# A change to a kernel

A Trainium2 kernel in raw Bass. Each change is traced through the code before it is run; then its result is given, and at the end why.

## The inputs

From the reference program:

~~~python
D_MODEL = 2048
BATCH = 1
SEQ = 256
DEPTH = 1
HEAD_DIM = 128
MIX_WIDTH = D_MODEL
NSA_HEADS = MIX_WIDTH // 2 // HEAD_DIM
NSA_KV_GROUPS = 2
NSA_HPG = NSA_HEADS // NSA_KV_GROUPS
MOBA_HEADS = MIX_WIDTH // 2 // HEAD_DIM
CMP_LEN = 32
CMP_STRIDE = 16
CMP_HIDDEN = HEAD_DIM
SEL_LEN = 64
SEL_TOPK = 16
WINDOW = 512
MOBA_BLOCK = 256
MOBA_TOPK = 3
D_FF = 4 * D_MODEL
ROPE_THETA = 10000.0
EPS = 1e-6
NSA_Q_CHUNK = 64
MOBA_Q_CHUNK = 16
NSA_Q_W = NSA_HEADS * HEAD_DIM
NSA_KV_W = NSA_KV_GROUPS * HEAD_DIM
NSA_GATE_W = 3 * NSA_HEADS
MOBA_W = MOBA_HEADS * HEAD_DIM
IN_WIDTHS = (NSA_Q_W,) + (NSA_KV_W,) * 6 + (NSA_GATE_W, MOBA_W, MOBA_W, MOBA_W)
IN_COLS = sum(IN_WIDTHS)
CHUNK = 64
Q_BLOCK = 128
SB_HEAD_DIM = 128
SB_WIDTH = D_MODEL // 4
SB_HEADS = SB_WIDTH // SB_HEAD_DIM
FOX_HEAD_DIM = 128
FOX_WIDTH = D_MODEL // 4
FOX_HEADS = FOX_WIDTH // FOX_HEAD_DIM
RWKV_HEAD_DIM = 64
RWKV_WIDTH = D_MODEL // 2
RWKV_HEADS = RWKV_WIDTH // RWKV_HEAD_DIM
DECAY_LORA = 64
def setup_inputs(seed=0):
    out = dict(first_inputs(seed))
    for name, value in second_inputs(seed + 1).items():
        if name != "x":
            out[name + "_2"] = value
    return out
def setup_inputs(seed=0):
    import zlib
    import numpy as np
    out = dict(_drawn_inputs(seed))
    spreads = {}
    factors = {'pre_norm_mix': 2.926,
     'cmp_k_pos': 8.0,
     'pre_norm_ffn': 2.689,
     'post_norm_ffn': 2.793,
     'rwkv_a0_2': 2.833,
     'rwkv_k_k_2': 47.485,
     'rwkv_ln_w_2': 2.933,
     'rwkv_ln_b_2': 32.023,
     'cmp_v_pos': 8.0}
    for name, (base, spread) in spreads.items():
        noise = np.random.default_rng([zlib.crc32(name.encode()), seed]).standard_normal(out[name].shape)
        drawn = base * np.exp(spread * noise) if base else spread * noise
        out[name] = __import__('jax').numpy.asarray(drawn.astype(out[name].dtype))
    for name, factor in factors.items():
        out[name] = (out[name] * factor).astype(out[name].dtype)
    return out
~~~

## The kernel

This version passes the check below. Parts that the changes do not touch are left out, as marked.

~~~python
from contextlib import ExitStack
import numpy as np
import concourse.bass as bass
from concourse import mybir
F32 = mybir.dt.float32
F32R = mybir.dt.float32r
ACT = mybir.ActivationFunctionType
ALU = mybir.AluOpType
AX = mybir.AxisListType
P = 128
D = 2048
T = 256
KT = D // P
TT = T // P
DH = 128
D_FF = 4 * D
# ... lines 17 to 20 left out
STEP_K = 4
GC = 512
GT = GC // P
RAW, SPLIT = 4, 2
FRONT = 3
CMP_LEN, CMP_STRIDE = 32, 16
NCMP = (T - CMP_LEN) // CMP_STRIDE + 1
NSA_H, GROUPS = 8, 2
QN, KC, VC, VS, VW, KS, KW, QM, KM, VM = 0, 8, 10, 12, 14, 16, 18, 20, 24, 28
MHALF = 12
PROJ1 = 44
GATES = 3 * NSA_H
# ... lines 33 to 51 left out
        self.at, self.flat, self.columns = {}, flat, columns
        t = lin = g = 0
        for name, groups, spg in layers:
# ... lines 55 to 63 left out
        L = self.at[name]
        return L["groups"] if name in self.flat else max(2, RAW // L["spg"])
    def block(self, name, r, s):
        before = self.columns.get(name, ())
        return r * self.at[name]["spg"] + s + sum(before[:r]) + (min(s, before[r]) if r < len(before) else 0)
def first_consts():
    pos = np.arange(T, dtype=np.float32)
# ... lines 71 to 89 left out
    before = same & (i[:, None] < i[None, :])
# ... lines 91 to 97 left out
def build_program(nc, a):
    layers = [("front", FRONT, 4), ("w_in", PROJ1 // GT - FRONT, 4), ("w_o", 4, 4),
              ("up_0", 8, 4), ("down_0", 4, 8), ("up_1", 8, 4), ("down_1", 4, 8),
              ("w_in2", PROJ2 // GT, 4), ("gates2", 12, 4), ("branch", 4, 4), ("w_out2", 4, 4),
              ("up2_0", 8, 4), ("down2_0", 4, 8), ("up2_1", 8, 4), ("down2_1", 4, 8)]
    WIN_ADA = [(0, 1, 0, 1), (2, 3, 1, 4)] + [(1, 1, 1, 1)] * 6
    WO_ADA = [(0, 0, 0, 0), (1, 1, 1, 1), (1, 1, 1, 1), (2, 1, 1, 0)]
    UP_ADA = (0, 4, 4, 4, 4, 0, 0, 0)
    L = Layers(layers, ("front", "w_in", "w_o", "up_0"), {"up_0": UP_ADA})
    NFRONT, NWIN, NWO = 32, 36, 12
# ... lines 108 to 116 stand in the diff
    w_up2, w_down2 = matrix(a["w_mlp_up_2"]), matrix(a["w_mlp_down_2"])
    weights = {"w_o": (matrix(a["w_o"]), 0, 0), "up_0": (w_up, 0, 0), "up_1": (w_up, 0, D_FF // 2),
               "down_0": (w_down, 0, 0), "down_1": (w_down, HT, 0),
               "w_in2": (matrix(a["w_in_2"]), 0, 0), "gates2": (matrix(a["w_gates_2"]), 0, 0),
               "w_out2": (matrix(a["w_out_2"]), 0, 0), "up2_0": (w_up2, 0, 0), "up2_1": (w_up2, 0, D_FF // 2),
               "down2_0": (w_down2, 0, 0), "down2_1": (w_down2, HT, 0)}
    top = [16512]
    def at(name, shape, dt, offset):
        return nc.alloc_sbuf_tensor_at(name, shape, dt, offset=offset)
# ... lines 126 to 136 left out
    raw = new("raw", [P, RAW, STEP_K, GC])
# ... lines 138 to 155 left out
    R0 = 229368 // 32 * 32 - 84 * 1024
    NC1 = 2 * T + 2 * TT * NCMP
    c1 = at("c1", [P, NC1], F32, B0)
# ... lines 159 to 169 left out
    sqo = at("sqo", [P, TT, GC], F32, R0 + 80 * 1024)
# ... lines 171 to 173 left out
    K1 = 1024
    proj = at("proj", [P, PROJ1, T], F32, R0)
    yf = at("yf", [P, 2, GT, T], F32, R0)
    x_f = at("x_f", [P, KT, T], F32, R0 + 52 * K1)
    std = at("std", [P, T], F32, R0 + 68 * K1)
    gwL = at("gwL", [P, KT, GATES], F32R, R0 + 69 * K1)
    ada_acc, ada_acc2 = at("ada_acc", [P, 2, 2, GC], F32, R0 + 76 * K1), at("ada_acc2", [P, 2, 2, GC], F32, B0)
    adas = [at(f"ada{n}", [P, STEP_K, GC], F32, o_)
            for n, o_ in enumerate((*(R0 + (20 + 8 * n) * K1 for n in range(4)), X0, X0 + 8 * K1))]
    assert B0 + 8 * K1 <= R0
    yHa, yLa = at("yHa", [P, 8, T], F32R, R0), at("yLa", [P, 8, T], F32R, R0 + 12 * K1)
    vtokN, vtokM = at("vtokN", [P, 4, TT, P], F32, R0 + 8 * K1), at("vtokM", [P, 8, TT, P], F32, R0 + 44 * K1)
    cw1 = at("cw1", [P, 2, CMP_LEN, P], F32, R0 + 20 * K1)
    xc = at("xc", [P, 2, CMP_LEN, GROUPS * NCMP], F32, R0 + 52 * K1)
    probs0 = at("probs0", [P, 2, 4, P], F32, R0 + 52 * K1)
    probs1 = at("probs1", [P, 2, 4, T], F32, R0 + 56 * K1)
    swap_c = at("swap_c", [P, 2, T], F32, R0 + 60 * K1)
    pT0 = at("pT0", [P, 4, T], F32, R0 + 64 * K1)
    pcT = at("pcT", [NCMP, 4, T], F32, R0 + 64 * K1)
    pT1 = at("pT1", [P, 4, P], F32, R0 + 68 * K1)
    pcmp = at("pcmp", [P, TT, 4, NCMP], F32, R0 + 70 * K1)
    gate = at("gate", [P, TT, GATES], F32, R0 + 71 * K1)
    posk = at("posk", [P, 2, CMP_LEN], F32, R0 + 71 * K1 + 256)
    cw2 = at("cw2", [P, 2, P], F32, R0 + 71 * K1 + 512)
    chid = at("chid", [P, 2, GROUPS * NCMP], F32, R0 + 71 * K1 + 1536)
    kcT = at("kcT", [P, GROUPS * NCMP], F32, R0 + 71 * K1 + 1792)
    vc = at("vc", [NCMP, GROUPS, P], F32, R0 + 73 * K1)
# ... lines 201 to 203 left out
    gw = at("gw", [P, KT, GATES], F32, SW0)
# ... lines 205 to 256 left out
    ps = nc.alloc_psum_tensor("ps", [P, 8, 512], F32)
    def flat(ap):
        return ap.rearrange("p a b -> p (a b)")
# ... lines 260 to 269 left out
    with ExitStack() as ctx:
        def sem(name):
            return ctx.enter_context(nc.semaphore(name))
        raw_in = [sem(f"raw_in{s}") for s in range(RAW)]
        wh_ready, wl_ready, step_done = sem("wh_ready"), sem("wl_ready"), sem("step_done")
        ada_in = [sem(f"ada_in{n}") for n in range(6)]
        ada_sum, ada_rows, mod_out = sem("ada_sum"), sem("ada_rows"), sem("mod_out")
        evacuated, coef_ready = sem("evacuated"), sem("coef_ready")
        consts_in, x_in, c1_in = sem("consts_in"), sem("x_in"), sem("c1_in")
        c_in, csig_ready, x_spill, x_tok_in = sem("c_in"), sem("csig_ready"), sem("x_spill"), sem("x_tok_in")
# ... lines 280 to 286 left out
        dve_chain, act_chain, pool_chain = sem("dve_chain"), sem("act_chain"), sem("pool_chain")
        gw_in, gw_hi, gw_lo, gate_done, gate_ready = (sem(n) for n in ("gw_in", "gw_hi", "gw_lo", "gate_done", "gate_ready"))
        swap_in, rope_cos, roped, pos_in = (sem("swap_c_in"), sem("swap_q_in")), sem("rope_cos"), sem("roped"), sem("pos_in")
        vT_done, vtok_ready = sem("vT_done"), sem("vtok_ready")
        cmp_in, xc_ready, cmp_sum, cmp_sig, cmp_hid, cmp_kv, cmp_ready = (
            sem(n) for n in ("cmp_in", "xc_ready", "cmp_sum", "cmp_sig", "cmp_hid", "cmp_kv", "cmp_ready"))
        scores, masked, exped, weight, probs_ready = (
            sem(n) for n in ("scores", "masked", "exped", "weight", "probs_ready"))
        pT_done, pT_ready, pv_done, oH_ready, oL_ready = (
            sem(n) for n in ("pT_done", "pT_ready", "pv_done", "oH_ready", "oL_ready"))
# ... lines 297 to 357 left out
        def lin(name, i, r, s=0):
            l, U = L[name], L.unroll(name)
            return l["l0"] + r * l["spg"] + s + i * (U * l["spg"])
# ... lines 361 to 383 left out
        def column_of(r):
            return GT * r if r < 2 else 20 + 8 * ((r - 2) % 3) + 4 * ((r - 2) // 3)
        rope_units = [(KC, 2, 3), (KS, 4, 5), (0, 4, 6), (4, 4, 7), (QM, 4, 8), (KM, 4, 9), (QM + MHALF, 4, 11), (KM + MHALF, 4, 12)]
# ... lines 387 to 390 left out
        for name in L.order:
            if name.startswith("up"):
                up_groups_before[name] = L[name]["g0"] - seen_up
                seen_up += L[name]["groups"]
        block = ctx.enter_context(nc.Block())
        @block.sync
        def _(sp):
            sp.dma_start(cvec[:, :], a["c"]).then_inc(c_in, 16)
            sp.dma_start(b_ada[:, :, :], a["b_ada"]).then_inc(consts_in, 16)
            sp.dma_start(common[:, :], a["common"]).then_inc(consts_in, 16)
            sp.dma_start(vecs[:, :, :], a["vecs"]).then_inc(consts_in, 16)
            def ada_block(j):
                if ada_before[j] >= 0:
# ... lines 404 to 445 stand in the diff
                    return
                for r in range(L[name]["groups"]):
                    for s in range(L[name]["spg"]):
                        if L.block(name, r, s) == j - RAW:
                            sp.wait_ge(wl_ready, RAW + lin(name, 0, r, s) + 1)
                        elif s < UP_ADA[r] and L.block(name, r, s) + 1 == j - RAW:
                            sp.wait_ge(ada_sum, STEP_K * (up_ada(r, s)[2] + 1))
            def flat_stream(name):
                w, k0, n0 = weights[name]
                for r in range(L[name]["groups"]):
                    for s in range(L[name]["spg"]):
                        j = L.block(name, r, s)
# ... lines 458 to 472 stand in the diff
            def stream(name):
                l, U = L[name], L.unroll(name)
                w, k0, n0 = weights[name]
                def body(i, r):
                    for s in range(l["spg"]):
                        slot, _ = raw_loads(name, i, r, s)
                        sp.wait_ge(wl_ready, lin(name, i, r, s) + 1)
                        sp.dma_start(raw[:, slot, :, :],
# ... lines 481 to 487 stand in the diff
            sp.wait_ge(ada_sum, STEP_K * 6 * KT)
            sp.dma_start(c2[:, :], a["c2"]).then_inc(c2_in, 16)
            sp.dma_start(rwv[:, :], a["rwv"]).then_inc(c2_in, 16)
            stream("w_in2")
            sp.wait_ge(y_ready, 4 * (XB + 1))
            sp.dma_start(a["out"].rearrange("(p r) t -> p (r t)", p=P), x[:, :, :].rearrange("p a f -> p (a f)")).then_inc(x_out, 16)
# ... lines 494 to 505 left out
            def branch_loads(i, r):
                for s, (w, k) in enumerate(((wa, 0), (wb, 0), (wc, 0), (wc, STEP_K))):
                    slot, _ = raw_loads("branch", i, r, s)
                    sp.wait_ge(wl_ready, lin("branch", i, r, s) + 1)
                    sp.dma_start(raw[:, slot, :, :], w[:, k:k + STEP_K, bass.ds(r * GC + i * (2 * GC), GC)]
                                 ).then_inc(raw_in[slot], 16)
# ... lines 512 to 514 left out
            for c in range(KT // GT):
                sp.wait_ge(outT_ready, c + 1)
                sp.dma_start(matrix(a["out"])[:, GT * c:GT * (c + 1), :], out_f[:, GT * c:GT * (c + 1), :]).then_inc(out_sem, 16)
            sp.wait_ge(out_sem, 16 * (KT // GT))
        @block.scalar
        def _(act):
            act.sem_inc(gstd_ready, 1)
            chain = Chain(act, act_chain)
            def split(name, i, r, s):
                slot, count = raw_loads(name, i, r, s)
                act.wait_ge(raw_in[slot], count)
                act.wait_ge(step_done, lin(name, i, r, s) + 1)
                nc.scalar.activation(wH[:, s % SPLIT if L[name]["spg"] > 1 else r % SPLIT, :, :], raw[:, slot, :, :],
                                     ACT.Copy).then_inc(wh_ready, 1)
# ... lines 529 to 546 left out
            def copy_to(dst, func=ACT.Copy):
                def evac(name, i, r):
                    act.wait_ge(step_done, SPLIT + lin(name, i, r, L[name]["spg"] - 1) + 1)
# ... lines 550 to 552 left out
            def square_relu(name, i, r):
                act.wait_ge(step_done, SPLIT + lin(name, i, r, L[name]["spg"] - 1) + 1)
# ... lines 555 to 560 left out
                nc.scalar.activation(flat(hidH[:, bass.ds(GT * r + i * (GT * L.unroll(name)), GT), :]), hid[:, :],
                                     ACT.Copy).then_inc(hidH_ready, 1)
            def out_tokens(name, i, r):
                act.wait_ge(step_done, SPLIT + lin(name, i, r, L[name]["spg"] - 1) + 1)
                nc.scalar.activation(o[:, :, bass.ds(GC * r + i * (GC * L.unroll(name)), GC)], ps[:, acc(name, r):acc(name, r) + 2, :],
                                     ACT.Copy).then_inc(evacuated, 1)
            def token_squares(name, i, r):
                act.wait_ge(step_done, SPLIT + lin(name, i, r, L[name]["spg"] - 1) + 1)
# ... lines 569 to 578 left out
            def take_rows(m, dst):
                act.wait_ge(rows_done, m + 1)
                nc.scalar.activation(dst[:, :], ps[:, 4:8, :].rearrange("p a b -> p (a b)"), ACT.Copy).then_inc(rows_ready, 1)
# ... lines 582 to 602 left out
            act.wait_ge(x_in, 16)
# ... lines 604 to 608 left out
            for n in range(2 * (KT // GT)):
                t, c = n // (KT // GT), n % (KT // GT)
                act.wait_ge(xT_done, n + 1)
                nc.scalar.activation(x[:, t, c * GC:(c + 1) * GC], ps[:, 5 + 2 * (n % 2), :], ACT.Copy).then_inc(xT_out, 1)
            act.wait_ge(gw_in, 16)
            nc.scalar.activation(gwH[:, :, :], gw[:, :, :], ACT.Copy).then_inc(gw_hi, 1)
            def front_split(c, n):
                l = FRONT * c + n
                act.wait_ge(raw_in[l % RAW], 16 * (l // RAW + 1))
                act.wait_ge(step_done, l + 1)
                nc.scalar.activation(wH[:, l % SPLIT, :, :], raw[:, l % RAW, :, :], ACT.Copy).then_inc(wh_ready, 1)
            for c in range(KT // STEP_K):
                front_split(c, 0)
                act.wait_ge(coef_ready, c + 1)
# ... lines 623 to 630 left out
                nc.scalar.activation(flat(actH[:, GT * c:GT * (c + 1), :]), flat(yf[:, c % 2, :, :]), ACT.Copy).then_inc(h_ready, 1)
                front_split(c, 1)
                front_split(c, 2)
            def front_out(n):
                act.wait_ge(step_done, SPLIT + FRONT * (KT // STEP_K - 1) + n + 1)
                if n == 0:
                    nc.scalar.activation(flat(proj[:, KC:KC + GT, :]), bank2(0), ACT.Copy).then_inc(evacuated, 1)
                    return
                k, v = KS + 2 * (n - 1), VS + 2 * (n - 1)
                nc.scalar.activation(flat(proj[:, k:k + 2, :]), ps[:, 2 * n, :], ACT.Copy)
                nc.scalar.activation(flat(proj[:, v:v + 2, :]), ps[:, 2 * n + 1, :], ACT.Copy).then_inc(evacuated, 1)
            def swap_halves(u):
                tile, n, out = rope_units[u]
                dst = swap_c if u == 0 else swap_q
                act.wait_ge(evacuated, out)
                if u >= 2:
                    act.wait_ge(roped, u)
                for lo, hi in ((0, P // 2), (P // 2, 0)):
# ... lines 649 to 657 stand in the diff
                kind = subs[b][0]
                act.wait_ge(masked, b + 1)
                for t in range(TT):
                    for h in range(4):
                        p = pcmp[:, t, h, :] if kind == "cmp" else (probs0, probs1)[t][:, b % 2, h, :]
                        bias = nmx[:, b % 2, t, h:h + 1]
                        if kind == "cmp":
                            ins = nc.scalar.activation(p, p, ACT.Exp, bias=bias, scale=SCALE)
                        else:
                            ins = nc.scalar.activation(p, p, ACT.Exp, bias=bias, scale=SCALE,
                                                       accum_out=rsum[:, b % 2, t, h:h + 1])
                ins.then_inc(exped, 1)
            def take_pT(b):
                if b:
                    act.wait_ge(pv_done, b)
                if subs[b][0] == "cmp":
                    act.wait_ge(pT_done, 3 * b + 3)
                    nc.scalar.activation(flat(pcT[:, :, :]), flat(ps[0:NCMP, 2:4, :]), ACT.Copy).then_inc(pT_ready, 3)
                    return
                for n, (dst, bank) in enumerate(((pT0[:, :, 0:P], 3), (pT0[:, :, P:T], 2), (pT1[:, :, :], 4))):
                    act.wait_ge(pT_done, 3 * b + n + 1)
                    nc.scalar.activation(dst, ps[:, bank, :].rearrange("p (h n) -> p h n", h=4), ACT.Copy).then_inc(pT_ready, 1)
            def out_high(b):
# ... lines 681 to 683 left out
                nc.scalar.activation(flat(dst), bank2(6), ACT.Copy).then_inc(oH_ready, 1)
            front_out(0)
            split("w_in", 0, 0, 0)
            swap_halves(0)
            front_out(1)
            split("w_in", 0, 0, 1)
# ... lines 690 to 694 left out
            split("w_in", 0, 0, 2)
            split("w_in", 0, 0, 3)
            act.wait_ge(xc_ready, 1)
            v_tokens(0, 3)
            v_tokens(1, 2)
            split("w_in", 0, 1, 0)
            w_in_out(0)
# ... lines 702 to 720 stand in the diff
                split("w_in", 0, r, 1)
                split("w_in", 0, r, 2)
                if subs[b][6]:
                    out_high(b)
                exps(b + 1)
                if r == 5:
                    v_tokens(2, 3)
                split("w_in", 0, r, 3)
                if r == 5:
                    v_tokens(3, 3)
            split("w_o", 0, 0, 0)
            exps(7)
            w_in_out(7)
            take_pT(6)
            split("w_o", 0, 0, 1)
# ... lines 736 to 755 left out
            def rwkv_early(i, ahead, part):
# ... lines 757 to 765 left out
                if part == 1:
                    wait(lora_done, 3, 4)
                    nc.scalar.activation(flat(gg[:, :, :]), ps[:, 5, :], ACT.Copy).then_inc(sig_ready, 1)
# ... lines 769 to 778 left out
            def rwkv_turn(i, more):
# ... lines 780 to 782 left out
                nc.scalar.activation(rtok[:, :, :, :].rearrange("p i j d -> p (i j d)"), ps[:, 4, :], ACT.Copy).then_inc(tok_ready, 1)
# ... lines 784 to 793 left out
                for f, m4 in enumerate(HALVES):
                    wait(x1_done, 2, f + 1)
                    nc.scalar.activation(flat(Xm[:, m4, :]), ps[:, f, :], ACT.Copy).then_inc(x1_ready, 1)
                for v in range(1, len(LEVELS)):
                    for f, m4 in enumerate(HALVES):
                        wait(w1_done, 10, 2 * v - 1 + f)
                        nc.scalar.activation(flat(W1[:, m4, :]), ps[:, f, :], ACT.Copy).then_inc(w1_ready, 1)
                for c in range(TT * 2):
                    wait(rhs_done, 4, c + 1)
                    nc.scalar.activation(rhs[:, :], ps[:, 0, 0:RHEADS * RHEAD], ACT.Copy).then_inc(rhs_ready, 1)
# ... lines 804 to 807 left out
                    nc.scalar.activation(uf[rows, :], ps[rows, 1, 0:RHEADS * RHEAD], ACT.Copy).then_inc(u_ready, 1)
# ... lines 809 to 811 left out
                nc.scalar.activation(flat(yb[:, :, :]), ps[:, 6, :], ACT.Copy).then_inc(yb_ready, 1)
# ... lines 813 to 817 left out
                nc.scalar.activation(flat(yH[:, bass.ds(2 * 4 + i * RJ, RJ), :]), flat(yb[:, :, :]), ACT.Copy).then_inc(ycH_ready, 1)
# ... lines 819 to 829 left out
            for n in range(4):
                act.wait_ge(v2T_done, n + 1)
                nc.scalar.activation(vtok2[:, 2 * n:2 * n + 2, :, :].rearrange("p a t d -> p (a t d)"), ps[:, 4 + n % 2, :],
                                     ACT.Copy).then_inc(v2_ready, 1)
# ... lines 834 to 893 left out
        def _(dve):
# ... lines 895 to 897 left out
            def split(name, i, r, s):
                slot, _ = raw_loads(name, i, r, s)
                l = lin(name, i, r, s)
                b = s % SPLIT if L[name]["spg"] > 1 else r % SPLIT
                dve.wait_ge(wh_ready, l + 1)
                dve.wait_ge(step_done, l + 1)
                nc.vector.tensor_tensor(wL[:, b, :, :], raw[:, slot, :, :], wH[:, b, :, :].bitcast(F32),
                                        ALU.subtract).then_inc(wl_ready, 1)
# ... lines 906 to 1006 left out
            def ada_block(j):
                dve.wait_ge(ada_in[ada_slot[j]], ada_count[j])
                total(j, adas[ada_slot[j]])
# ... lines 1010 to 1029 left out
            def front_coefficients(c):
# ... lines 1031 to 1033 left out
                nc.vector.scalar_tensor_tensor(coef[:, 0, part], mod[:, 1, part], 1.0, vecs[:, 0, part], ALU.add, ALU.mult
                                               ).then_inc(coef_ready, 1)
# ... lines 1036 to 1055 left out
            next_block = [NFRONT]
            def ada_blocks(n):
                for _ in range(n):
                    ada_block(next_block[0])
                    next_block[0] += 1
            def rope(u):
                tile, n, _ = rope_units[u]
                half = swap_c if u == 0 else swap_q
                dve.wait_ge(swap_in[u > 0], 32 * max(u, 1))
                if u == 0:
                    dve.wait_ge(c1_in, 16)
# ... lines 1067 to 1069 left out
            def compress_inputs():
                dve.wait_ge(pos_in, 16)
# ... lines 1072 to 1104 left out
            def weights_of(b):
                kind, q, _, _, gk, _, _ = subs[b]
# ... lines 1107 to 1123 left out
            def out_low(b):
# ... lines 1125 to 1128 left out
                nc.vector.tensor_tensor(flat(dst), bank2(6), flat(high).bitcast(F32), ALU.subtract).then_inc(oL_ready, 1)
            split("w_in", 0, 0, 0)
            rope(0)
            split("w_in", 0, 0, 1)
            compress_inputs()
            rope(1)
            ada_blocks(1)
            split("w_in", 0, 0, 2)
            split("w_in", 0, 0, 3)
            ada_blocks(1)
            split("w_in", 0, 1, 0)
            ada_blocks(2)
            rope(2)
            split("w_in", 0, 1, 1)
# ... lines 1143 to 1157 stand in the diff
                b = r - 2
                split("w_in", 0, r, 0)
                ada_blocks(1)
                split("w_in", 0, r, 1)
                if r in rope_in:
                    rope(rope_in[r])
                ada_blocks(1)
                split("w_in", 0, r, 2)
# ... lines 1166 to 1169 left out
                ada_blocks(1)
                weights_of(b + 1)
                split("w_in", 0, r, 3)
                ada_blocks(1)
# ... lines 1174 to 1200 left out
            def up_totals(i, r, s):
                if s < UP_ADA[r]:
                    slot, count, j = up_ada(r, s)
                    dve.wait_ge(raw_in[slot], count)
# ... lines 1205 to 1515 left out
        def _(pe):
# ... lines 1517 to 1525 left out
            def layer_t(name, xH, xL, arrives=None, rows=None):
                spg = L[name]["spg"]
                pe.wait_ge(evacuated, 2 + L[name]["g0"])
                def body(i, r):
                    pe.wait_ge(evacuated, grp(name, i, r) + 1)
                    peeled = isinstance(i, int) and i == 0 and r == 0
                    for s in range(spg):
                        if arrives and peeled:
                            pe.wait_ge(arrives[0], arrives[1] + s + 1)
                        pe.wait_ge(wl_ready, RAW + lin(name, i, r, s) + 1)
                        b = s % SPLIT
                        for k in range(STEP_K):
                            kk = s * STEP_K + k
                            for t in range(TT):
                                ts = slice(t * P, (t + 1) * P)
                                for j, (v, w) in enumerate(((xH, wH), (xH, wL), (xL, wH))):
                                    ins = nc.tensor.matmul(ps[:, acc(name, r) + t, :], v[:, kk, ts], w[:, b, k, :],
                                                           start=(kk == 0 and j == 0), stop=(kk == STEP_K * spg - 1 and j == 2),
                                                           skip_group_check=True)
# ... lines 1545 to 1559 left out
            def layer(name, xH, xL, arrives=None, turn=None):
                spg = L[name]["spg"]
                pe.wait_ge(evacuated, 2 + L[name]["g0"])
                def body(i, r):
                    pe.wait_ge(evacuated, grp(name, i, r) + 1)
                    for s in range(spg):
                        if arrives and isinstance(i, int) and i == 0 and r == 0:
                            pe.wait_ge(arrives[0], arrives[1] + s + 1)
                        pe.wait_ge(wl_ready, RAW + lin(name, i, r, s) + 1)
# ... lines 1569 to 1598 left out
            def ada_total(g, bank, col):
                pe.wait_ge(ada_sum, 4 * STEP_K * (g + 1))
                if g > 8:
                    pe.wait_ge(mod_out, g - 8)
                for n in range(GT):
                    for j in range(2):
                        ins = nc.tensor.matmul(ps[:, bank, col + n:col + n + 1], ada_sums(g)[:, j, n * P:(n + 1) * P],
                                               ones[:, 0:1], start=(n == 0 and j == 0), stop=(j == 1), skip_group_check=True)
                ins.then_inc(ada_rows, 1)
            def gate_part(c):
                for t in range(TT):
                    for k in range(STEP_K * c, STEP_K * (c + 1)):
                        for j, (v, w) in enumerate(((actH, gwH), (actL, gwH), (actH, gwL))):
                            ins = nc.tensor.matmul(ps[:, 7, t * GATES:(t + 1) * GATES], v[:, k, t * P:(t + 1) * P], w[:, k, :],
                                                   start=(t == 0 and k == 0 and j == 0), stop=(k == KT - 1 and j == 2),
# ... lines 1614 to 1624 stand in the diff
                    pe.wait_ge(wl_ready, RAW + l + 1)
                    for k in range(STEP_K):
                        kk = c * STEP_K + k
                        for m in range(GT):
                            out = ps[:, 2 * n + m // 2, (m % 2) * T:(m % 2 + 1) * T]
                            cols = slice(m * P, (m + 1) * P)
                            for j, (w, v) in enumerate(((wH, actH), (wH, actL), (wL, actH))):
                                ins = nc.tensor.matmul(out, w[:, l % SPLIT, k, cols], v[:, kk, :],
# ... lines 1633 to 1638 stand in the diff
            ins.then_inc(gate_done, 1)
            def w_in_step(r, s):
                if s == 0:
                    pe.wait_ge(evacuated, 3 if r == 0 else 2 + FRONT + r)
                pe.wait_ge(wl_ready, RAW + lin("w_in", 0, r, s) + 1)
                for k in range(STEP_K):
                    kk = s * STEP_K + k
                    for n in range(GT):
                        out = ps[:, n // 2, (n % 2) * T:(n % 2 + 1) * T]
                        cols = slice(n * P, (n + 1) * P)
                        for j, (w, v) in enumerate(((wH, actH), (wH, actL), (wL, actH))):
                            ins = nc.tensor.matmul(out, w[:, s % SPLIT, k, cols], v[:, kk, :],
                                                   start=(kk == 0 and j == 0 and n % 2 == 0),
                                                   stop=(kk == KT - 1 and j == 2), skip_group_check=True)
                ins.then_inc(step_done, 1)
            def w_o_step(r, s):
                if s == 0:
                    pe.wait_ge(evacuated, grp("w_o", 0, r) + 1)
                pe.wait_ge(wl_ready, RAW + lin("w_o", 0, r, s) + 1)
                for k in range(STEP_K):
                    kk = s * STEP_K + k
                    for t in range(TT):
                        ts = slice(t * P, (t + 1) * P)
                        for j, (low, w) in enumerate(((False, wH), (False, wL), (True, wH))):
                            ins = nc.tensor.matmul(ps[:, acc("w_o", r) + t, :], ycols(low, kk)[:, ts], w[:, s % SPLIT, k, :],
                                                   start=(kk == 0 and j == 0), stop=(kk == KT - 1 and j == 2),
                                                   skip_group_check=True)
# ... lines 1666 to 1672 left out
            def score(b):
                kind, q, kt, _, _, _, _ = subs[b]
                pe.wait_ge(roped, roped_for[b])
                if b >= 1:
                    pe.wait_ge(masked, b)
                    pe.wait_ge(pT_ready, 3 * (b if b < 7 else 6))
                if kind == "cmp":
                    for t in range(TT):
                        for h in range(4):
                            c = (t * 4 + h) * NCMP
                            ins = nc.tensor.matmul(ps[:, 2, c:c + NCMP], proj[:, q + h, t * P:(t + 1) * P],
                                                   kcT[:, kt * NCMP:(kt + 1) * NCMP], start=(t == 0 and h == 0), stop=True,
                                                   skip_group_check=True)
                else:
                    for h in range(4):
                        nc.tensor.matmul(ps[:, 2, h * P:(h + 1) * P], proj[:, q + h, 0:P], proj[:, kt[h], 0:P],
                                         start=(h == 0), stop=True, skip_group_check=True)
                    for h in range(4):
                        ins = nc.tensor.matmul(ps[:, 4 + h // 2, (h % 2) * T:(h % 2 + 1) * T], proj[:, q + h, P:T],
                                               proj[:, kt[h], :], start=(h % 2 == 0), stop=True, skip_group_check=True)
                ins.then_inc(scores, 1)
# ... lines 1694 to 1708 left out
            def values(b):
                kind, _, g, vs, _, first, last = subs[b]
                if first and out_of[b]:
                    pe.wait_ge(oL_ready, out_of[b])
                pe.wait_ge(pT_ready, 3 * b + 3)
                for h in range(4):
                    out = ps[:, 6 + h // 2, (h % 2) * T:(h % 2 + 1) * T]
                    if kind == "cmp":
                        ins = nc.tensor.matmul(out, vc[:, g, :], pcT[:, h, :], start=False, stop=last, skip_group_check=True)
                    else:
                        nc.tensor.matmul(out, vtok(vs[h])[:, 0, :], pT0[:, h, :], start=(first and h % 2 == 0), stop=False,
                                         skip_group_check=True)
                        ins = nc.tensor.matmul(out[:, P:T], vtok(vs[h])[:, 1, :], pT1[:, h, :], start=False, stop=last,
                                               skip_group_check=True)
                ins.then_inc(pv_done, 1)
            w_in_step(0, 0)
            w_in_step(0, 1)
            pe.wait_ge(evacuated, 5)
            v_turned(0, VS, 3)
# ... lines 1728 to 1746 stand in the diff
                             skip_group_check=True)
            for g in range(GROUPS):
# ... lines 1749 to 1756 stand in the diff
                    pe.wait_ge(vtok_ready, 4)
                pe.wait_ge(mod_out, r)
                transposes(b)
                w_in_step(r, 0)
                if b == 0:
                    pe.wait_ge(cmp_ready, GROUPS)
                values(b)
                score(b + 1)
                ada_total(8 + r, 3, 0)
                w_in_step(r, 1)
# ... lines 1767 to 1769 left out
                w_in_step(r, 2)
# ... lines 1771 to 1778 left out
            pe.wait_ge(evacuated, emptied("w_in"))
# ... lines 1780 to 1788 left out
            pe.wait_ge(oL_ready, 3)
            w_o_step(0, 2)
            pe.wait_ge(oL_ready, 4)
# ... lines 1792 to 1811 left out
            def rwkv_early(i, ahead, part):
# ... lines 1813 to 1816 left out
                for j in range(RJ):
                    c, t = slice(j * P, (j + 1) * P), slice(j * T, (j + 1) * T)
                    if part == 0:
                        ins = nc.tensor.matmul(ps[:, 3, t], lw[0:64, 0, c], proj2[0:64, SPEC, :], start=(j == 0), stop=True,
                                               skip_group_check=True)
                    if part == 1:
                        ins = nc.tensor.matmul(ps[:, 4, t], lw[64:P, 0, c], proj2[64:P, SPEC, :], start=(j == 0), stop=True,
                                               skip_group_check=True)
                    if part == 2:
                        ins = nc.tensor.matmul(ps[:, 5, t], lw[:, 1, c], proj2[:, SPEC + 1, :], start=(j == 0), stop=False,
                                               skip_group_check=True)
                if part == 2:
                    for j in range(RJ):
                        c, t = slice(j * P, (j + 1) * P), slice(j * T, (j + 1) * T)
                        ins = nc.tensor.matmul(ps[:, 5, t], lw[96:P, 2, c], proj2[96:P, SPEC + 2, :], start=False, stop=True,
                                               skip_group_check=True)
# ... lines 1833 to 1838 left out
            def rwkv_turn(i, more):
# ... lines 1840 to 1859 left out
                for n, src in enumerate((BT, KTt)):
# ... lines 1861 to 1863 left out
                    for h, (j, hh) in enumerate(hs):
                        for t in range(TT):
                            ins = nc.tensor.matmul(ps[:, 4 * n + h, t * 2 * P:(t + 1) * 2 * P], src[:, j, t * P:(t + 1) * P],
                                                   AR[hh][:, j, t, :, :].rearrange("p a t -> p (a t)"), start=(t == 0), stop=True,
                                                   skip_group_check=True)
# ... lines 1869 to 1895 left out
                for c in range(TT * 2):
# ... lines 1897 to 1899 left out
                    for h, (j, hh) in enumerate(hs):
                        out = ps[:, 0, h * RHEAD:(h + 1) * RHEAD]
                        nc.tensor.matmul(out, AR[hh][:, j, t, 0, :], ST[:, j, hh * RHEAD:(hh + 1) * RHEAD], start=(h == 0), stop=False,
                                         skip_group_check=True)
# ... lines 1904 to 2075 left out
~~~

## The check

Each version is built for the chip and then run in the instruction-level simulator with its race detector on. The run must end, and the outputs must be finite and agree with the reference within bounds. A version can fail by a data race, a semaphore race, a deadlock, NaN or inf, wrong values, a read of memory that it has not written, or a refusal by the build. The simulator fills memory that was never written with NaN and refuses most reads of bytes that still belong to an earlier tile.

## Change 1, to the kernel above

~~~diff
--- before.py
+++ after.py
@@ -108,9 +108,12 @@
     NBEFORE = NFRONT + NWIN + NWO
     assert sum(map(sum, WIN_ADA)) == NWIN and sum(map(sum, WO_ADA)) == NWO and NBEFORE + sum(UP_ADA) == 96
     ada_chunk = [c + 4 * h for c in range(4) for h in range(2)] + list(range(8, 24))
-    ada_slot = [j % 4 for j in range(NFRONT)] + [4 + j % 2 for j in range(NWIN)] + [j % 2 for j in range(NWO)]
+    ada_slot = ([j % 4 for j in range(NFRONT)] + [4 + j % 2 for j in range(12)] + [(4, 5, 2, 3)[j % 4] for j in range(12)]
+                + [(4, 5, 2)[j % 3] for j in range(6)] + [4 + j % 2 for j in range(6)] + [j % 2 for j in range(NWO)])
     ada_count = [16 * ada_slot[:j + 1].count(ada_slot[j]) for j in range(NBEFORE)]
     ada_before = [max((i for i in range(j) if ada_slot[i] == ada_slot[j]), default=-1) for j in range(NBEFORE)]
+    ada_next = {i: [j for j in range(NFRONT, NBEFORE) if ada_before[j] == i and (j < NFRONT + NWIN) == (i < NFRONT + NWIN)]
+                for i in range(NBEFORE)}
     def matrix(ap):
         return ap.rearrange("(k p) n -> p k n", p=P)
     w_ada, w_in, w_up, w_down = matrix(a["w_ada"]), matrix(a["w_in"]), matrix(a["w_up"]), matrix(a["w_down"])
@@ -404,42 +407,79 @@
                     sp.wait_ge(ada_sum, STEP_K * (ada_before[j] + 1))
                 if j == NFRONT:
                     sp.wait_ge(x_spill, 16)
+                if ada_slot[j] in (2, 3) and ada_slot[j] != ada_slot[j - 4] and j >= NFRONT:
+                    sp.wait_ge(cmp_sum, 1)
                 sp.dma_start(adas[ada_slot[j]][:, :, :], ada_source(j)).then_inc(ada_in[ada_slot[j]], 16)
-            def w_in_block(l, k, tile):
+            def weight_block(l):
                 sp.wait_ge(wl_ready, l + 1)
-                sp.dma_start(raw[:, l % RAW, :, :], w_in[:, k * STEP_K:(k + 1) * STEP_K, tile * P:tile * P + GC]
-                             ).then_inc(raw_in[l % RAW], 16)
+                if l < 12:
+                    k, w, n = l // FRONT, w_in, (KC + GT * (l % FRONT)) * P
+                elif l < L["w_o"]["l0"]:
+                    r, k = (l - 12) // STEP_K, l % STEP_K
+                    w, n = w_in, column_of(r) * P
+                else:
+                    r, k = (l - L["w_o"]["l0"]) // STEP_K, l % STEP_K
+                    w, n = weights["w_o"][0], r * GC
+                sp.dma_start(raw[:, l % RAW, :, :], w[:, k * STEP_K:(k + 1) * STEP_K, n:n + GC]).then_inc(raw_in[l % RAW], 16)
+            for j in range(2):
+                ada_block(j)
+            sp.dma_start(x_f[:, :, :], matrix(a["x"])).then_inc(x_in, 16)
+            for j in range(2, 4):
+                ada_block(j)
+            sp.dma_start(gw[:, :, :], matrix(a["w_gate"])).then_inc(gw_in, 16)
+            sp.dma_start(c1[:, :], a["c1"]).then_inc(c1_in, 16)
             for c in range(KT // STEP_K):
                 for n in range(8):
-                    ada_block(8 * c + n)
-                    if c == 0 and n == 1:
-                        sp.dma_start(x_f[:, :, :], matrix(a["x"])).then_inc(x_in, 16)
-                    if n in (3, 5, 7):
-                        m = (n - 3) // 2
-                        w_in_block(FRONT * c + m, c, KC + GT * m)
-                    if c == 1 and n == 0:
+                    if 8 * c + n + 4 < NFRONT:
+                        ada_block(8 * c + n + 4)
+                    if c == 0 and n in (1, 3, 5, 7):
+                        weight_block(n // 2)
+                    if c and n in (0, 2, 5):
+                        weight_block(FRONT * (c - 1) + n // 2 + RAW)
+                    if c == 1 and n == 1:
                         sp.wait_ge(xT_out, 2 * (KT // GT))
                         sp.dma_start(a["out"].rearrange("(p r) t -> p (r t)", p=P), x[:, :, :].rearrange("p a f -> p (a f)")
                                      ).then_inc(x_spill, 16)
-                if c == 0:
-                    sp.dma_start(gw[:, :, :], matrix(a["w_gate"])).then_inc(gw_in, 16)
-                    sp.dma_start(c1[:, :], a["c1"]).then_inc(c1_in, 16)
-            next_block = [NFRONT]
-            def ada_blocks(n):
-                for _ in range(n):
-                    ada_block(next_block[0])
-                    next_block[0] += 1
+            sp.wait_ge(ada_sum, STEP_K * NFRONT)
+            sp.dma_start(posk[:, :, :], a["pos"]).then_inc(pos_in, 16)
+            weight_block(9 + RAW)
+            sp.dma_start(cw1[:, 0, :, :], a["cmp_k_w1"].rearrange("(l d) h -> d l h", d=P)).then_inc(cmp_in, 16)
+            weight_block(10 + RAW)
+            sp.dma_start(cw1[:, 1, :, :], a["cmp_v_w1"].rearrange("(l d) h -> d l h", d=P)).then_inc(cmp_in, 16)
+            sp.dma_start(cw2[:, 0, :], a["cmp_k_w2"]).then_inc(cmp_in, 16)
+            sp.dma_start(cw2[:, 1, :], a["cmp_v_w2"]).then_inc(cmp_in, 16)
+            weight_block(11 + RAW)
+            ada_block(NFRONT)
+            ada_block(NFRONT + 1)
+            used = NFRONT
             for r in range(L["w_in"]["groups"]):
                 for s in range(STEP_K):
-                    w_in_block(lin("w_in", 0, r, s), s, column_of(r))
-                    if r == 0 and s == 1:
-                        sp.wait_ge(ada_sum, STEP_K * NFRONT)
-                        sp.dma_start(posk[:, :, :], a["pos"]).then_inc(pos_in, 16)
-                        sp.dma_start(cw1[:, 0, :, :], a["cmp_k_w1"].rearrange("(l d) h -> d l h", d=P)).then_inc(cmp_in, 16)
-                        sp.dma_start(cw1[:, 1, :, :], a["cmp_v_w1"].rearrange("(l d) h -> d l h", d=P)).then_inc(cmp_in, 16)
-                        sp.dma_start(cw2[:, 0, :], a["cmp_k_w2"]).then_inc(cmp_in, 16)
-                        sp.dma_start(cw2[:, 1, :], a["cmp_v_w2"]).then_inc(cmp_in, 16)
-                    ada_blocks(WIN_ADA[r][s])
+                    weight_block(lin("w_in", 0, r, s) + RAW)
+                    for j in range(used, used + WIN_ADA[r][s]):
+                        for n in ada_next[j]:
+                            ada_block(n)
+                    used += WIN_ADA[r][s]
+                    if r == 2 and s == 0:
+                        for n in range(NFRONT + 12, NFRONT + 24):
+                            if ada_slot[n] in (2, 3) and ada_before[n] < NFRONT:
+                                ada_block(n)
+            sp.wait_ge(ada_sum, STEP_K * (NFRONT + NWIN))
+            for r in range(L["w_o"]["groups"]):
+                for s in range(STEP_K):
+                    l = lin("w_o", 0, r, s) + RAW
+                    if l < L["up_0"]["l0"]:
+                        weight_block(l)
+                    if r == 0 and s == 0:
+                        sp.dma_start(x[:, :, :].rearrange("p a f -> p (a f)"), a["out"].rearrange("(p r) t -> p (r t)", p=P)
+                                     ).then_inc(x_tok_in, 16)
+                    if r == 0 and s == 2:
+                        sp.wait_ge(oL_ready, 4)
+                        ada_block(used)
+                        ada_block(used + 1)
+                    for j in range(used, used + WO_ADA[r][s]):
+                        for n in ada_next[j]:
+                            ada_block(n)
+                    used += WO_ADA[r][s]
             def ring_free(name, j):
                 if j < RAW or not L.columns.get(name):
                     sp.wait_ge(wl_ready, L[name]["l0"] + j + 1)
@@ -458,15 +498,7 @@
                         ring_free(name, j)
                         sp.dma_start(raw[:, j % RAW, :, :], w[:, k0 + s * STEP_K:k0 + (s + 1) * STEP_K, n0 + r * GC:n0 + (r + 1) * GC]
                                      ).then_inc(raw_in[j % RAW], 16)
-                        if name == "w_o":
-                            if r == 0 and s == 3:
-                                sp.wait_ge(ada_sum, STEP_K * (NFRONT + NWIN))
-                                sp.dma_start(x[:, :, :].rearrange("p a f -> p (a f)"), a["out"].rearrange("(p r) t -> p (r t)", p=P)
-                                             ).then_inc(x_tok_in, 16)
-                            if r == 1 and s == 0:
-                                sp.wait_ge(oL_ready, 4)
-                            ada_blocks(WO_ADA[r][s])
-                        elif s < UP_ADA[r]:
+                        if s < UP_ADA[r]:
                             slot, _, n = up_ada(r, s)
                             ring_free(name, j + 1)
                             sp.dma_start(raw[:, slot, :, :], ada_source(n)).then_inc(raw_in[slot], 16)
@@ -481,7 +513,6 @@
                                      w[:, k0 + s * STEP_K:k0 + (s + 1) * STEP_K, bass.ds(n0 + r * GC + i * (U * GC), GC)]
                                      ).then_inc(raw_in[slot], 16)
                 over_groups(sp, name, 0, body)
-            flat_stream("w_o")
             flat_stream("up_0")
             for name in ("down_0", "up_1", "down_1"):
                 stream(name)
@@ -649,9 +680,13 @@
                     act.dma_start(dst[lo:lo + P // 2, :, :], proj[hi:hi + P // 2, tile:tile + n, :]).then_inc(swap_in[u > 0], 16)
             def w_in_out(r):
                 act.wait_ge(step_done, SPLIT + lin("w_in", 0, r, STEP_K - 1) + 1)
+                if r == 6:
+                    act.wait_ge(ada_sum, STEP_K * (NFRONT + 30))
                 nc.scalar.activation(flat(proj[:, tile_of(r):tile_of(r) + GT, :]), bank2(0), ACT.Copy).then_inc(evacuated, 1)
             def v_tokens(n, bank):
                 act.wait_ge(vT_done, n + 1)
+                if n == 2:
+                    act.wait_ge(ada_sum, STEP_K * (NFRONT + 24))
                 dst = vtokN[:, 2 * n:2 * n + 2, :, :] if n < 2 else vtokM[:, 2 * n - 4:2 * n - 2, :, :]
                 nc.scalar.activation(dst.rearrange("p a t d -> p (a t d)"), ps[:, bank, :], ACT.Copy).then_inc(vtok_ready, 1)
             def exps(b):
@@ -702,19 +737,20 @@
             swap_halves(2)
             split("w_in", 0, 1, 1)
             split("w_in", 0, 1, 2)
+            split("w_in", 0, 1, 3)
+            exps(0)
             act.wait_ge(cmp_sum, 1)
             nc.scalar.activation(flat(chid[:, :, :]), ps[:, 6, 0:2 * GROUPS * NCMP], ACT.Sigmoid).then_inc(cmp_sig, 1)
-            split("w_in", 0, 1, 3)
-            exps(0)
-            act.wait_ge(cmp_kv, 1)
-            nc.scalar.activation(kcT[:, :], ps[:, 7, 0:GROUPS * NCMP], ACT.Copy)
-            for g in range(GROUPS):
-                nc.scalar.activation(vc[:, g, :], ps[0:NCMP, 7, 64 + g * P:64 + (g + 1) * P], ACT.Copy
-                                     ).then_inc(cmp_ready, 1)
             for r in range(2, 8):
                 b = r - 2
                 split("w_in", 0, r, 0)
                 w_in_out(r - 1)
+                if r == 2:
+                    act.wait_ge(cmp_kv, 1)
+                    nc.scalar.activation(kcT[:, :], ps[:, 7, 0:GROUPS * NCMP], ACT.Copy)
+                    for g in range(GROUPS):
+                        nc.scalar.activation(vc[:, g, :], ps[0:NCMP, 7, 64 + g * P:64 + (g + 1) * P], ACT.Copy
+                                             ).then_inc(cmp_ready, 1)
                 if r in rope_in:
                     swap_halves(rope_in[r])
                 take_pT(b)
@@ -1143,15 +1179,15 @@
             ada_blocks(3)
             split("w_in", 0, 1, 2)
             ada_blocks(1)
-            dve.wait_ge(cmp_sig, 1)
-            nc.vector.tensor_tensor(flat(chid[:, :, :]), ps[:, 6, 0:2 * GROUPS * NCMP], flat(chid[:, :, :]), ALU.mult
-                                    ).then_inc(cmp_hid, 1)
             modulation(8, 3)
             split("w_in", 0, 1, 3)
             mask_max(0)
             ada_blocks(2)
             dve.wait_ge(gate_ready, 1)
             weights_of(0)
+            dve.wait_ge(cmp_sig, 1)
+            nc.vector.tensor_tensor(flat(chid[:, :, :]), ps[:, 6, 0:2 * GROUPS * NCMP], flat(chid[:, :, :]), ALU.mult
+                                    ).then_inc(cmp_hid, 1)
             modulation(9, 3)
             ada_blocks(2)
             for r in range(2, 8):
@@ -1614,11 +1650,13 @@
                                                    skip_group_check=True)
                 return ins
             pe.wait_ge(std_ready, 1)
+            def front_total(g):
+                if g % 2 == 0 and g:
+                    pe.wait_ge(coef_ready, g // 2)
+                ada_total(g, 6, GT * (g // 2 + 4 * (g % 2)))
+            front_total(0)
+            front_total(1)
             for c in range(KT // STEP_K):
-                if c:
-                    pe.wait_ge(coef_ready, c)
-                for h in range(2):
-                    ada_total(2 * c + h, 6, GT * (c + 4 * h))
                 pe.wait_ge(act_ready, c + 1)
                 for n in range(FRONT):
                     l = FRONT * c + n
@@ -1633,6 +1671,10 @@
                                                        start=(kk == 0 and j == 0 and m % 2 == 0),
                                                        stop=(kk == KT - 1 and j == 2), skip_group_check=True)
                     ins.then_inc(step_done, 1)
+                    if c < 3 and n == 1:
+                        front_total(2 * c + 2)
+                if c < 3:
+                    front_total(2 * c + 3)
                 if c == 0:
                     pe.wait_ge(gw_lo, 1)
                 ins = gate_part(c)
@@ -1728,19 +1770,25 @@
             v_turned(1, VW, 2)
             w_in_step(0, 2)
             w_in_step(0, 3)
+            def compress(lo, hi):
+                for i in range(lo, hi):
+                    n, l = i // CMP_LEN, i % CMP_LEN
+                    ins = nc.tensor.matmul(ps[:, 6, n * GROUPS * NCMP:(n + 1) * GROUPS * NCMP], cw1[:, n, l, :], xc[:, n, l, :],
+                                           start=(i == 0), stop=(l == CMP_LEN - 1), skip_group_check=True)
+                return ins
             w_in_step(1, 0)
             pe.wait_ge(xc_ready, 1)
             pe.wait_ge(cmp_in, 64)
-            for n in range(2):
-                for l in range(CMP_LEN):
-                    ins = nc.tensor.matmul(ps[:, 6, n * GROUPS * NCMP:(n + 1) * GROUPS * NCMP], cw1[:, n, l, :], xc[:, n, l, :],
-                                           start=(n == 0 and l == 0), stop=(l == CMP_LEN - 1), skip_group_check=True)
-            ins.then_inc(cmp_sum, 1)
+            compress(0, 22)
             w_in_step(1, 1)
             pe.wait_ge(vtok_ready, 2)
+            score(0)
+            compress(22, 43)
             ada_total(8, 3, 0)
-            score(0)
             w_in_step(1, 2)
+            compress(43, 64).then_inc(cmp_sum, 1)
+            ada_total(9, 3, 0)
+            w_in_step(1, 3)
             pe.wait_ge(cmp_hid, 1)
             pe.wait_ge(gate_ready, 1)
             nc.tensor.matmul(ps[:, 7, 0:GROUPS * NCMP], cw2[:, 0, :], chid[:, 0, :], start=True, stop=True,
@@ -1749,8 +1797,6 @@
                 ins = nc.tensor.matmul(ps[0:NCMP, 7, 64 + g * P:64 + (g + 1) * P], chid[:, 1, g * NCMP:(g + 1) * NCMP],
                                        cw2[:, 1, :], start=False, stop=True, skip_group_check=True)
             ins.then_inc(cmp_kv, 1)
-            ada_total(9, 3, 0)
-            w_in_step(1, 3)
             for r in range(2, 8):
                 b = r - 2
                 if r == 6:
~~~

### Trace

1. Hunks in order.
   - Tables: `ada_slot` is rewritten for blocks 32 to 67 (slots 4, 5, then 4, 5, 2, 3, then 4, 5, 2, then 4, 5), and `ada_next` is new.
   - SP: `weight_block` replaces `w_in_block`; front loads run four ada blocks ahead; `posk`, `cw1`, `cw2` and the reload of `x` move; slots 2 and 3 wait on `cmp_sum`.
   - `flat_stream`: the w_o branch and call go.
   - ACT: `w_in_out(6)` and `v_tokens(2)` wait on `ada_sum`; the sigmoid moves behind `exps(0)`, the `kcT`/`vc` copies into r == 2.
   - DVE: the `cmp_sig` wait and the `chid` product move behind `mask_max(0)` and `weights_of(0)`.
   - PE: `front_total` is interleaved (bank 6); compress is cut into 0-22, 22-43 and 43-64 (bank 6), with `score(0)` between; `ada_total(9)` and `w_in_step(1, 3)` move before the kv products (bank 7).

2. Weight coverage. Front c == 0 issues 0..3; c = 1, 2, 3 issue 4-6, 7-9, 10-12; then 13, 14, 15. The w_in loop issues 12+4r+s+4, that is 16..47, and the w_o loop 48..59, guarded by up_0's l0 = 60. Each appears once. `wl_ready >= l + 1`, with the initial RAW count that PE's `RAW + l + 1` implies, means block l-4 is split, so the slot is free.

3. Ada chain. Blocks 32 and 33 are explicit; 32→34 up to 43→45; at r == 2, s == 0 comes 44→48, then 46 and 47 are issued; then 47→51, 54→58, 56→59, 58→61, 59→62, 65→67. Slot 3 ends at 55 and slot 2 at 61. Blocks 68 and 69 follow `oL_ready` 4, then 68→70 to 77→79. Each load waits for its slot's preceding block to be summed, so `ada_in` holds one transfer per slot and the counts hold.

4. Do slots 2 and 3 overwrite live bytes? Slot 2 is R0+36K..44K, proj tiles 36..43; slot 3 is R0+44K..52K, the start of `vtokM`; both overlap `cw1` (R0+20K..52K). For 46, slot[42] is 4, so `cmp_sum` is awaited; 47 likewise. By `rope_units`, evacuation 12 (r = 6) fills tile 36; `w_in_out(6)` waits for 4*62 = 248, block 61 summed. `v_tokens(2)` waits for 224, block 55. DVE reaches 55 at the end of r = 4 and 61 within r = 6, before ACT needs them. Those lines close it.

5. Front totals. `start` clears bank 6's bits, not its data, and `front_total(2)` waits for `coef_ready` 1, set after the coefficients of chunk 0. Group 2 needs blocks 0..11, all issued in c == 0. The DVE front loop is left out, so its exact interleaving with weights 4 to 6 cannot be walked; nothing printed shows a cycle.

6. Compress accumulation. The only `start` is at i == 0. Columns 0..29 take n = 0, columns 30..59 n = 1. Between the pieces PE writes banks 0 and 1 (`w_in_step`), 2, 4, 5 (`score(0)`) and 3 (`ada_total`). The Trainium skill limits `first_mm` clearing to the bank written, so bank 6 keeps its partial sums.

7. Does the new order deadlock? DVE's `modulation(8, 3)` needs total 8, which needs block 35, summed after `split(1, 0)`. Total 9 needs block 39, summed before `modulation(8, 3)`. `split(1, 3)` needs step (1, 1). `weights_of(0)` needs `exps(0)`, which needs `mask_max(0)`; then ACT waits `cmp_sum`, DVE `cmp_sig`, PE `cmp_hid`, ACT `cmp_kv`. No loop appears.

8. Bank 7: the kv products write it after `gate_ready`; ACT reads it after `cmp_kv`; `values(0)` waits for `cmp_ready`. Bank 6 is read by ACT and then DVE before `cmp_hid`, ahead of `values(0)`. Closed.

9. SBUF lifetime of compress's operands. `xc` is [128, 2, 32, 30] fp32 at R0+52K, 120 bytes per l, 7680 bytes in all. `probs0` is also at R0+52K, `probs1` at R0+56K. For b = 0, `probs0[:, 0]` is offset 0..2048 of that area (i = 0..17), and `probs1[:, 0]` is offset 4096..8192. Compress item i = 34 starts at 3840+240 = 4080, so items 34..63 touch `probs1[:, 0]`. Is `probs1` written before compress has read `xc`?

10. Which kind is subs[0]? Before the change `score(0)` was issued ahead of the kv products and `kcT`, so it cannot be "cmp". It therefore uses the probs buffers: `exps` runs `nc.scalar.activation(p, p, ACT.Exp, ...)` in place on `probs0`/`probs1` after `masked`, so the masked scores must be put there earlier by `mask_max(0)` on DVE, and ACT then writes them itself.

11. Before the change, all 64 compress products preceded `score(0)` on PE, and DVE waited on `cmp_sig` before `mask_max(0)`. Now PE runs compress(0,22), step (1,1), `score(0)`, compress(22,43), total 8, step (1,2), then `compress(43, 64).then_inc(cmp_sum, 1)`.

12. Is DVE's `mask_max(0)` behind that last piece? The waits on its path are: scores 1 (before compress 22-43), `ada_rows` for total 8 (after item 42, before item 43), and `split(1, 3)`'s `step_done` of 12+7+1 = 20, which with the SPLIT head start covers step (1,1) only. The rows of total 9 are awaited only at `modulation(9, 3)`, after `mask_max(0)`. ACT's `exps(0)` also stands before `act.wait_ge(cmp_sum, 1)`, and `split(1, 3)` on ACT waits only for step (1,1). The body of `mask_max` is left out but unchanged, and the diff shows the compress ordering supplied by the waits now moved.

13. So DVE, then ACT, write R0+56K..60K while PE may still owe step (1,2), 48 matmuls, and its 21 compress reads of `xc[:, 1, 11..31]`, offsets 3840+1320 = 5160 up to 7680. No semaphore orders them. Items 0..42 are covered through total 8; items 43..63 are not.

14. Weighing: the slot tables, the SP order and the bank use hold up as far as printed. The unordered write over `xc` is present on every run; it can also spoil the compressed values, yet the race detector would name the access first. The forecast is a data race between `mask_max(0)`/`exps(0)` writing `probs1` and the last compress piece reading `xc`.

Verdict before the run: it fails with a data race (chance of passing: 6 in 100).

### Result

The version failed with a data race.

~~~text
RaceCondition: Single-core race (core 0)
READ(xc_98) without proper synchronization with prior op WRITE(probs1_100) which is DVE instruction #212, but this READ is only synchronized with DVE instructions through #204.
Prior Instruction I-4238 : DVE TensorTensor out=[dt.float32@probs1_100_set:[[2048, 128], [1, 1024]]] in=[dt.float32@ps_set+2048:[[4096, 128], [1, 1024]], dt.float32@common_55_set+256:[[513, 128], [0, 4], [1, 256]]] op=AluOpType.add  update:S[dve_chain]++1
Current Instruction I-8395 :  PE Matmult out=[dt.float32@ps_set+3102:[[4096, 128], [1, 30]]] in=[dt.float32@xc_98_set+1290:[[1920, 128], [1, 30]], dt.float32@cw1_97_set+5504:[[8192, 128], [1, 128]]] start_tensor_calc=False stop_tensor_calc=False tile_size=(128, 128) tile_position=(0, 0) 
~~~

## Trying a fix

Step 13 found this fault. DVE #212 is the masked add into `probs1[:, 0]`; the PE read at `xc` element 1290 is n = 1, l = 11, item 43, first of `compress(43, 64)`. A repair must hold `mask_max(0)` for that piece's `cmp_sum`, keeping the split order.

~~~diff
--- before.py
+++ after.py
@@ -1182,4 +1182,5 @@
             modulation(8, 3)
             split("w_in", 0, 1, 3)
+            dve.wait_ge(cmp_sum, 1)
             mask_max(0)
             ada_blocks(2)
~~~

`cmp_sum` follows all 64 products, so DVE's write over `xc` is ordered, and ACT's `exps(0)` follows through `masked`. PE needs only total 8 and `split("w_in", 0, 1, 2)` before that increment, both ahead of the new wait, so no cycle appears. The `chid` chain still comes after it. The main risk is a second fault hidden by the first, in the rebuilt SP order or the front totals, whose DVE lines are left out; passing is more likely than not. Chance of passing: 77 in 100.

The patched version passed the check.

The pass confirms that `cmp_sum` before `mask_max(0)` is enough in the simulator; the patched version was not run on a chip. It cures the fault, and the mask now waits for step (1, 2) and the last piece. "A repair must hold `mask_max(0)` for that piece's `cmp_sum`" is too strong: with `score(0)` put behind `compress(43, 64)` on PE, the wait for the scores would order the write as well. That placement was not run. "needs only total 8" is false: PE also waits for `xc_ready`, `cmp_in`, `vtok_ready` and `roped`.

## Why change 1 failed

The deciding rule, from the code and the message: where two tensors share SBUF bytes and one engine still reads those bytes through the first while another engine writes them through the second, semaphores must order the write after the last read, directly or through a chain of waits.

Before the change these lines were protected: PE issued every compress product ahead of `score(0)`, and DVE stood at `dve.wait_ge(cmp_sig, 1)` before the mask.

A chip would be exposed too: the Trainium skill's "Trainium Architecture — The Big Picture" calls unsynced access to the same memory a real hazard. Not run.

The trace in hindsight. The forecast was right, for the right cause. Steps 9 to 13 decided it.

Step 4 is false on "the start of `vtokM`": `vtokM` is 8 × 2 × 128 × 4 = 8192 bytes, so slot 3 covers all of it; the finding does not depend on this. Step 5 is false on "all issued in c == 0": blocks 0 to 3 are issued before the loop over `c`, and c == 0 issues 4 to 11. Nothing in the forecast depends on it.

Steps 10 and 12 rested on the left-out bodies of `mask_max` and `modulation`; the message confirms that DVE writes `probs1` from the score banks. Step 5's left-out DVE front loop could not be walked; the patched version keeps the new front order and passes. No second fault showed.

To carry over. When a change delays one engine's reads of a buffer or moves a wait past another engine's work, list every tensor placed on the same bytes and check that each first write is still ordered after the last read of the same bytes, directly or through other waits.
